# A change to a kernel

A Trainium2 kernel in Tile. Each change is traced through the code before it is run; then its result is given, and at the end why.

## The inputs

From the reference program:

~~~python
D_MODEL = 1024
BATCH = 1
SEQ = 2048
DEPTH = 2
CHUNK = 64
N_EVEN = (DEPTH + 1) // 2
N_ODD = DEPTH // 2
A_WIDTH = D_MODEL // 2
A_HEAD_DIM = 128
A_HEADS = A_WIDTH // A_HEAD_DIM
A_SUB = 8
A_NSUB = CHUNK // A_SUB
B_WIDTH = D_MODEL // 2
B_HEAD_DIM = 64
B_HEADS = B_WIDTH // B_HEAD_DIM
B_DECAY_LORA = 64
B_ICL_LORA = 64
B_VRES_LORA = 32
C_WIDTH = D_MODEL
C_BLOCKS = 4
C_BLOCK_DIM = C_WIDTH // C_BLOCKS
C_CONV = 4
C_POW = 8.0
EVEN_SPLITS = (A_WIDTH, 2 * A_WIDTH, 3 * A_WIDTH, 4 * A_WIDTH, 4 * A_WIDTH + B_WIDTH, 4 * A_WIDTH + 2 * B_WIDTH, 4 * A_WIDTH + 3 * B_WIDTH, 4 * A_WIDTH + 4 * B_WIDTH)
EVEN_COLS = 4 * A_WIDTH + 5 * B_WIDTH
ODD_COLS = 2 * C_WIDTH
DEEPNORM_ALPHA = (2.0 * DEPTH) ** 0.25
DEEPNORM_BETA = (8.0 * DEPTH) ** -0.25
LN_EPS = 1e-5
RMS_EPS = 1e-6
B_GN_EPS = B_HEAD_DIM * 1e-5
kernel_name = 'hybrid_hgrn2_rwkv7_rglru_deepnorm_encoder'
_first_inputs = setup_inputs
_narrow_inputs = setup_inputs
~~~

The reference program's inputs, by name, type and shape:

~~~text
x: float32 [1, 2048, 1024]
c: float32 [1, 1024]
ada_w: float32 [2, 1024, 3072]
ada_b: float32 [2, 3072]
ln_g: float32 [2, 1024]
ln_b: float32 [2, 1024]
ev_w_in: float32 [1, 1024, 4608]
ev_w_out: float32 [1, 1024, 1024]
a_lb_logits: float32 [1, 512]
a_norm_g: float32 [1, 512]
b_mu: float32 [1, 5, 512]
b_w0: float32 [1, 512]
b_w1: float32 [1, 512, 64]
b_w2: float32 [1, 64, 512]
b_a0: float32 [1, 512]
b_a1: float32 [1, 512, 64]
b_a2: float32 [1, 64, 512]
b_kk: float32 [1, 512]
b_ka: float32 [1, 512]
b_rk: float32 [1, 8, 64]
b_gn_g: float32 [1, 512]
b_gn_b: float32 [1, 512]
b_vmu: float32 [0, 512]
b_v0: float32 [0, 512]
b_v1: float32 [0, 512, 32]
b_v2: float32 [0, 32, 512]
od_w_in: float32 [1, 1024, 2048]
od_conv_w: float32 [1, 4, 1024]
od_conv_b: float32 [1, 1024]
od_wa: float32 [1, 4, 256, 256]
od_ba: float32 [1, 4, 256]
od_wx: float32 [1, 4, 256, 256]
od_bx: float32 [1, 4, 256]
od_lam: float32 [1, 1024]
od_w_out: float32 [1, 1024, 1024]
~~~

## The kernel

This version passes the check below. Parts that the changes do not touch are left out, as marked.

~~~python
import math
from contextlib import ExitStack, contextmanager
import numpy as np
import concourse.bacc as bacc
import concourse.bass as bass
import concourse.tile as tile
from concourse import mybir
from concourse.bass_utils import run_bass_kernel_spmd
from concourse.masks import make_identity
from concourse._compat import with_exitstack
F32 = mybir.dt.float32
F32R = mybir.dt.float32r
BF16 = mybir.dt.bfloat16
U8 = mybir.dt.uint8
AF = mybir.ActivationFunctionType
ALU = mybir.AluOpType
AX = mybir.AxisListType
PSUM = bass.MemoryType.PSUM
DRAM = bass.MemoryType.DRAM
P = 128
D = 1024
KT = 8
BLK = 512
SBT = 1024
LEVELS = (32, 16, 8, 4, 2, 1)
ALPHA = math.sqrt(2.0)
DECAY_C = math.exp(-0.5)
INV_STEPS = 6
LN_EXP = "natural_log_exp_and_others"
VEC_FIELDS = (
# ... lines 31 to 36 left out
    ("a0", 4),
    ("kk", 4),
    ("ka", 4),
    ("rk", 4),
# ... lines 41 to 45 left out
    ("bx", 8),
    ("lam", 8),
)
VOFF = {}
# ... lines 50 to 53 left out
NVEC = _o
WO0 = (
    (1, "b_kk", 1), (1, "b_m1", 1), (1, "b_ep", 1), (3, "b_bk", 1), (1, "a_b", 1), (1, "a_e", 1), (1, "a_lf", 1),
    (1, "a_kz", 1), (2, "b_zg", 1), (2, "b_bkt", 1), (2, "b_sv", 2),
)
DBG = {}
@with_exitstack
def tile_encoder(
    ctx: ExitStack,
    tc: tile.TileContext,
    xT: bass.AP,
# ... lines 65 to 69 left out
    ln_b: bass.AP,
    w_ev: bass.AP,
    w_evo: bass.AP,
    w_zT: bass.AP,
# ... lines 74 to 79 left out
):
    nc = tc.nc
    NT = x.shape[0]
    NSB = NT // SBT
    def dbg(name, ap):
        if name in DBG:
            nc.sync.dma_start(DBG[name], ap)
    dram = ctx.enter_context(tc.tile_pool(name="dram", bufs=1, space=DRAM))
    cst = ctx.enter_context(tc.tile_pool(name="cst", bufs=1))
    hp = ctx.enter_context(tc.tile_pool(name="hp", bufs=1))
    wp = ctx.enter_context(tc.tile_pool(name="wp", bufs=4))
    up = ctx.enter_context(tc.tile_pool(name="up", bufs=11))
    sp_ = ctx.enter_context(tc.tile_pool(name="sp", bufs=1))
    pool = [None]
    @contextmanager
    def phase(name):
        before = pool[0]
        with tc.tile_pool(name=name, bufs=1) as p:
            pool[0] = p
            yield
        pool[0] = before
    class _Cur:
        def tile(self, *a, **k):
            return pool[0].tile(*a, **k)
    tp = _Cur()
    ps = ctx.enter_context(tc.tile_pool(name="ps", bufs=1, space=PSUM))
    o_dr = [dram.tile([KT, P, NT], F32, name=f"o_dr{l}") for l in range(2)]
    m_dr = [dram.tile([KT, P, NT], F32, name=f"m_dr{l}") for l in range(2)]
    x1_dr = dram.tile([NT, D], F32, name="x1_dr")
    wf_dr = dram.tile([2, P, KT, P], F32, name="wf_dr")
    gate_dr = [dram.tile([1, D], F32, name=f"gate_dr{l}") for l in range(2)]
    const_phase = phase("start")
    const_phase.__enter__()
    ident = cst.tile([P, P], F32, name="ident")
    make_identity(nc, ident)
    ones = cst.tile([P, 1], F32, name="ones")
    nc.vector.memset(ones, 1.0)
    bones = cst.tile([P, P], F32, name="bones")
    nc.vector.memset(bones, 1.0)
    ones_r = cst.tile([P, P], F32R, name="ones_r")
    nc.vector.tensor_copy(ones_r, bones)
    nc.vector.memset(bones[0:64, 64:128], 0.0)
    nc.vector.memset(bones[64:128, 0:64], 0.0)
    cen = cst.tile([P, P], F32, name="cen")
    nc.vector.scalar_tensor_tensor(out=cen, in0=bones, scalar=-1.0 / 64.0, in1=ident, op0=ALU.mult, op1=ALU.add)
    ident2 = cst.tile([P, 64], F32, name="ident2")
    for i in range(2):
        nc.vector.tensor_copy(ident2[64 * i : 64 * i + 64], ident[64 * i : 64 * i + 64, 64 * i : 64 * i + 64])
    vec = cst.tile([P, NVEC], F32, name="vec")
    nc.sync.dma_start(vec, vecs)
    def V(name, i):
        o = VOFF[name] + i
        return vec[:, o : o + 1]
    def VV(name, n):
        o = VOFF[name]
        return vec[:, o : o + n]
    cond = cst.tile([P, KT], F32, name="cond")
    nc.scalar.activation(cond, VV("c", KT), AF.Silu)
    md = [cst.tile([P, 16], F32, name=f"md{l}") for l in range(2)]
    sh = [m[:, 0:8] for m in md]
    sc1 = [m[:, 8:16] for m in md]
    def mod_add(acc, w, k, first):
        if first:
            nc.vector.tensor_scalar_mul(acc, w, cond[:, k : k + 1])
        else:
            nc.vector.scalar_tensor_tensor(
                out=acc, in0=w, scalar=cond[:, k : k + 1], in1=acc, op0=ALU.mult, op1=ALU.add
            )
    def mod_bias(l, j, pm):
        js = slice(4 * j, 4 * j + 4)
        o = VOFF[f"adb{l}"] + 4 * j
        nc.vector.scalar_tensor_tensor(
            out=md[l][:, js], in0=pm, scalar=0.0 if j < 2 else 1.0, in1=vec[:, o : o + 4], op0=ALU.add, op1=ALU.add
        )
    def mod_cols(l, j, acc, wtile):
        for k in range(KT):
            w = wtile(j, k)
            nc.sync.dma_start(w, ada_w[l, k * P : (k + 1) * P, j * BLK : (j + 1) * BLK])
            mod_add(acc, w, k, first=k == 0)
    def mod_vec(l, j, acc):
        pm = ps.tile([P, 4], F32, name=f"pm{l}_{j}", tag="ta")
        for i in range(4):
            nc.tensor.matmul(pm[:, i : i + 1], acc[:, i * P : (i + 1) * P], ones, start=True, stop=True)
        mod_bias(l, j, pm)
    def mod_gate(l, n, acc):
        pg = ps.tile([P, BLK], F32, name=f"pg{l}_{n}", tag="ta")
        nc.tensor.matmul(pg[0:1], ones, acc, start=True, stop=True)
        gr = up.tile([P, BLK + 3], F32, name=f"gr{l}_{n}", tag="u")[0:1, 0:BLK]
        nc.sync.dma_start(gr, ada_bg[l][:, n * BLK : (n + 1) * BLK])
        nc.vector.scalar_tensor_tensor(out=gr, in0=pg[0:1], scalar=1.0, in1=gr, op0=ALU.add, op1=ALU.add)
        nc.sync.dma_start(gate_dr[l][:, n * BLK : (n + 1) * BLK], gr)
    def mod_start(j):
        acc = [tp.tile([P, BLK], F32, name=f"acc0_{j}_{i}", tag=f"acc{i}", bufs=2) for i in range(2)]
        for k in range(KT):
            w = tp.tile([P, BLK], F32, name=f"adw0_{j}_{k}", tag="adw", bufs=20)
# ... lines 175 to 185 left out
    def x_tile(sb, b, k):
        src = up.tile([P, BLK + 3], F32, name=f"xt{sb}_{b}_{k}", tag="u")[:, 0:BLK]
        t0 = sb * SBT + b * BLK
        nc.sync.dma_start(src, xT[k, :, t0 : t0 + BLK])
        return src
    zw = [tp.tile([P, D], F32, name=f"zw{ct}") for ct in range(4)]
    lw = tp.tile([P, 4, 2, P], F32, name="lw")
# ... lines 193 to 198 left out
    wf = tp.tile([P, 2, KT, P], F32, name="wf")
    for k in range(KT):
        pf = ps.tile([P, 2, P], F32, name=f"pf{k}", tag="mm", bufs=2)
# ... lines 202 to 215 left out
    def late_modulation_steps(l, js):
        wt = ("a_e", "a_lf", "a_w", "a_w")
        for i, j in enumerate(js):
            acc = tp.tile([P, BLK], F32, name=f"acc{l}_{j}", tag=("a_b", "a_kz")[i % 2])
            def wtile(j, k):
                t = wt[k % 4]
                return tp.tile([P, BLK], F32, name=f"adw{l}_{j}_{k}", tag=t, bufs=2 if t == "a_w" else 1)
# ... lines 223 to 228 left out
    smask = cst.tile([P, BLK], BF16, name="smask")
    nc.vector.memset(smask, 1.0)
    nc.vector.memset(smask.rearrange("p (c t) -> p c t", t=64)[:, :, 0:1], 0.0)
    eps_ln = cst.tile([P, 1], F32, name="eps_ln")
    nc.vector.memset(eps_ln, 1e-5)
    eps_rms = cst.tile([P, 1], F32, name="eps_rms")
    nc.vector.memset(eps_rms, 1e-6)
    eps_gn = cst.tile([P, 1], F32, name="eps_gn")
    nc.vector.memset(eps_gn, 64e-5)
    kk_bias = cst.tile([P, 1], F32, name="kk_bias")
    nc.vector.memset(kk_bias, 8.5 * math.log(2.0))
    omu = cst.tile([P, 12], F32, name="omu")
    nc.vector.tensor_scalar(out=omu, in0=VV("mu", 12), scalar1=-1.0, scalar2=1.0, op0=ALU.mult, op1=ALU.add)
    oka = cst.tile([P, 4], F32, name="oka")
    nc.vector.tensor_scalar(out=oka, in0=VV("ka", 4), scalar1=-1.0, scalar2=1.0, op0=ALU.mult, op1=ALU.add)
    bmask = cst.tile([P, P], BF16, name="bmask")
    lmask = cst.tile([P, 6, 32], U8, name="lmask")
    dmask = cst.tile([P, P], U8, name="dmask")
    cv = cst.tile([P, 8], F32, name="cv")
    def mixer_constants():
        tmp = up.tile([P, BLK + 3], F32, name="tmp", tag="u")
# ... lines 250 to 278 left out
        lam = VV("lam", 8)
# ... lines 280 to 293 left out
    def ln_exp_after(ins):
        with tc.issue_after(ins.ins), tc.high_priority():
            nc.scalar.preload_act_table_set(LN_EXP)
    def exact_ln(out, in_, after, **kw):
        with tc.high_priority():
            load = nc.scalar.preload_act_table_set("natural_log")
            tc.add_manual_dep(
                load.ins, after.ins.name,
                mybir.DependencyInfo(mybir.DependencyClass.Sync, mybir.DependencyReason.DATA), reason="exact_ln",
            )
            with tc.issue_after(load.ins):
                ln = nc.scalar.activation(out, in_, AF.Ln, **kw)
        ln_exp_after(ln)
    def split(hi, lo, src, eng=None, hi_eng=None):
        (hi_eng or nc.scalar.copy)(hi, src)
        return (eng or nc.vector).tensor_tensor(out=lo, in0=src, in1=hi.bitcast(F32), op=ALU.subtract)
    def h_tiles(key):
        hi = [[hp.tile([P, BLK], F32R, name=f"hh_{key}_{b}_{k}", tag=f"hh{b}{k}") for k in range(KT)] for b in range(2)]
        lo = [[hp.tile([P, BLK], F32R, name=f"hl_{key}_{b}_{k}", tag=f"hl{b}{k}") for k in range(KT)] for b in range(2)]
        return hi, lo
    def prep_h(l, sb, b, k, xt):
        t0 = sb * SBT + b * BLK
        h = tp.tile([P, BLK], F32, name=f"h{l}_{sb}_{b}_{k}", tag=f"h{b}{k}")
# ... lines 317 to 319 left out
        else:
            if k == 0:
                for j in range(4):
                    xt[j] = tp.tile([P, D], F32, name=f"x1_{sb}_{b}_{j}", tag="x1", bufs=6)
                    nc.sync.dma_start(xt[j], x1_dr[t0 + j * P : t0 + (j + 1) * P, :])
            src = ps.tile([P, BLK], F32, name=f"xp{sb}_{b}_{k}", tag=("oa", "yb")[k % 2])
            for j in range(4):
                nc.tensor.transpose(src[:, j * P : (j + 1) * P], xt[j][:, k * P : (k + 1) * P], ident)
        nc.scalar.activation(h, src, AF.Identity, scale=sc1[l][:, k : k + 1], bias=sh[l][:, k : k + 1])
        return h
    def make_h(l, sb, pre):
        hi, lo = h_tiles(f"h{l}_{sb}")
# ... lines 332 to 345 left out
    def load_w(src, name, nk=KT, raws=None, ahead=0):
        with tc.high_priority(offset=ahead):
            return split_w(src, name, nk, raws)
    def split_w(src, name, nk, raws):
        wh, wl = [], []
        for i in range(2):
            n = min(4, nk - 4 * i)
            if raws is None:
                raw = wp.tile([P, 4, P], F32, name=f"raw_{name}_{i}", tag="raw", bufs=2)[:, 0:n]
# ... lines 355 to 357 left out
            hi = wp.tile([P, 4, P], F32R, name=f"wh_{name}_{i}", tag="wh")
            lo = wp.tile([P, 4, P], F32R, name=f"wl_{name}_{i}", tag="wl")
# ... lines 360 to 363 left out
    def mm3(pt, ah, al, bh, bl, first, last):
        nc.tensor.matmul(pt, ah, bl, start=first, stop=False)
        nc.tensor.matmul(pt, ah, bh, start=False, stop=False)
        nc.tensor.matmul(pt, al, bh, start=False, stop=last)
    def proj_steps(src, name, hs, evac, w=None, ahead=0):
        wh, wl = w or load_w(src, name, ahead=ahead)
        for b in range(2):
            yield from half_steps(wh, wl, name, hs, b, evac)
    def half_steps(wh, wl, name, hs, b, evac):
        pt = ps.tile([P, BLK], F32, name=f"pp_{name}_{b}", tag="mm", bufs=2)
        for k in range(KT):
            mm3(pt, wh[k], wl[k], hs[0][b][k], hs[1][b][k], k == 0, k == KT - 1)
            if k in (1, 3, 5):
                yield
        evac(b, pt)
        yield
    def proj(*a, **k):
        for _ in proj_steps(*a, **k):
            pass
    def proj_start_steps(ws, hs):
        pts = {}
        for half in range(2):
            for i, (name, (wh, wl), evac) in enumerate(ws):
                for b in range(2):
                    if half == 0:
                        pts[i, b] = ps.tile([P, BLK], F32, name=f"pp_{name}_{b}", tag=("mm", "tb")[i], bufs=2)
# ... lines 390 to 396 left out
    def out_weights(l, sb, w_out, tiles):
        plan = dict(raw={}, wo=([[], []], [[], []]))
        def fetch():
            plan["gb"] = [up.tile([P, BLK + 3], F32, name=f"gb{l}_{sb}_{n}", tag="u")[:, 0:BLK] for n in range(2)]
            todo = [(n, k) for n in range(2) for k in range(KT)]
            for t in tiles():
                for i in range(t.shape[1]):
                    n, k = todo.pop(0)
                    plan["raw"][n, k] = t[:, i]
                    nc.sync.dma_start(t[:, i], w_out[k, :, n * BLK : (n + 1) * BLK])
            for n in range(2):
                nc.sync.dma_start(
                    plan["gb"][n], gate_dr[l][:, n * BLK : (n + 1) * BLK].broadcast_to([P, BLK])
                )
        def half(n):
            for k in range(KT):
                hi, lo = (
                    hp.tile([P, BLK], F32R, name=f"h{c}_wo{l}_{sb}_{n}_{k}", tag=f"h{c}{n}{k}") for c in "hl"
                )
                plan["wo"][0][n].append(hi)
                plan["wo"][1][n].append(lo)
                split(
                    hi, lo, plan["raw"][n, k],
                    nc.gpsimd if n and k in (1, 4) else None,
                    nc.vector.tensor_copy if n and k in (3, 6) else None,
                )
        plan.update(fetch=fetch, half=half)
        return plan
    def out_proj(l, sb, plan, src_x, dst, tail, after):
        wo, gb = plan["wo"], plan["gb"]
        rs, ws = {}, {}
        def load(j):
            t0 = sb * SBT + j * P
            nm = f"{l}_{sb}_{j}"
            rs[j] = tp.tile([P, D], F32, name=f"r_{nm}", tag="r", bufs=3)
            nc.sync.dma_start(rs[j], src_x[t0 : t0 + P, :])
            mh, ml = load_w(m_dr[l][0 : KT - 1, :, t0 : t0 + P].rearrange("k p t -> p k t"), f"mx_{nm}", KT - 1, ahead=100)
            tj = slice(j % 4 * P, (j % 4 + 1) * P)
            mh.append(tail[j // 4][0][:, tj])
            ml.append(tail[j // 4][1][:, tj])
            ws[j] = mh, ml
        def half(j, n):
# ... lines 439 to 441 left out
            pt = ps.tile([P, BLK], F32, name=f"po_{nm}_{n}", tag="mm", bufs=2)
# ... lines 443 to 445 left out
            y = tp.tile([P, BLK], F32, name=f"y_{nm}_{n}", tag="y", bufs=2)
# ... lines 447 to 450 left out
        def norm(j):
# ... lines 452 to 454 left out
            st = tp.tile([P, 2, 6], F32, name=f"st_{nm}", tag="st", bufs=2)
            for n in range(2):
                nc.vector.bn_stats(out=st[:, n], in_=r[:, n * BLK : (n + 1) * BLK])
            mv = tp.tile([P, 4], F32, name=f"mv_{nm}", tag="mv", bufs=2)
# ... lines 459 to 474 left out
        lg = tp.tile([P, D], F32, name=f"lg{l}_{sb}", tag="lg")
        nc.sync.dma_start(lg, ln_g[l].broadcast_to([P, D]))
        lb = tp.tile([P, D], F32, name=f"lb{l}_{sb}", tag="lb")
# ... lines 478 to 485 left out
    def gate_steps(l, sb, hs, wsrc, ct0, order, tail, plan):
        def half(name, dt=F32):
            return up.tile([P, BLK + 3], dt, name=f"{name}_{l}_{sb}", tag="u")[:, 0:BLK]
        t0 = sb * SBT
        def tile_evac(n, k, whole):
            go, oi = {}, {}
            def silu_mul(bs):
                for b in bs:
                    silu = nc.scalar.activation(go[b], go[b], AF.Silu)
                if l == 0:
                    ln_exp_after(silu)
                for b in bs:
                    nc.vector.tensor_mul(go[b], go[b], oi[b])
            def evac(b, pt):
                if b == 0 and l == 0:
                    g2 = tp.tile([P, 2, BLK], F32, name=f"go_{l}_{sb}_{k}", tag=("lr", "sgi")[n % 2])
                    go.update({0: g2[:, 0], 1: g2[:, 1]})
                if l:
                    go[b] = half(f"go{k}_{b}")
                nc.scalar.copy(go[b], pt)
                bs = (range(2) if b else ()) if whole else (b,)
                for j in bs:
                    oi[j] = half(f"oi{k}_{j}")
                    nc.sync.dma_start(oi[j], o_dr[l][k, :, t0 + j * BLK : t0 + (j + 1) * BLK])
                if len(bs):
                    silu_mul(bs)
                if k == order[-1]:
                    hl = [half(f"m{i}_{b}", F32R) for i in range(2)]
                    split(hl[0], hl[1], go[b])
                    tail.append(hl)
                else:
                    for j in bs:
                        nc.sync.dma_start(m_dr[l][k, :, t0 + j * BLK : t0 + (j + 1) * BLK], go[j])
            return evac
        for n, k in enumerate(order[:-2]):
            yield from proj_steps(wsrc[ct0(k)], f"g{l}_{sb}_{k}", hs, tile_evac(n, k, True), ahead=100 * l)
        ws = [load_w(wsrc[ct0(k)], f"g{l}_{sb}_{k}", ahead=100 * l) for k in order[-2:]]
        evacs = [tile_evac(KT - 2 + i, k, False) for i, k in enumerate(order[-2:])]
        plan["fetch"]()
        for b in range(2):
            for i in range(2):
                yield from half_steps(*ws[i], f"g{l}_{sb}_{order[KT - 2 + i]}", hs, b, evacs[i])
            plan["half"](b)
    a_state = [None] * 4
    st_tiles = []
    for i in range(1):
        t = cst.tile([P, BLK], F32, name=f"st_{i}")
        nc.gpsimd.memset(t, 0.0)
        st_tiles.append(t)
    def a_steps(hh, sb, b, us):
        q, z, iv = (us[i][b][:, 0:BLK] for i in range(3))
        nm = f"a{hh}_{sb}_{b}"
        def t2k(tag, bufs=1, dt=F32):
            return tp.tile([P, BLK], dt, name=f"{tag}_{nm}", tag=tag, bufs=bufs)
        e = t2k("a_e")
        nc.scalar.activation(e, z, AF.Abs)
        nc.scalar.activation(e, e, AF.Exp, scale=-1.0)
# ... lines 543 to 552 left out
        st = st_tiles[0]
        v128 = lambda t: t.rearrange("p (j two t) -> p j two t", two=2, t=64)
        half = lambda t, h: t.rearrange("p (n two h) -> p n two h", two=2, h=h)
        def decays(li):
            h = LEVELS[li]
            w = tp.tile([P, BLK], F32, name=f"w{li}_{nm}", tag="a_w", bufs=2)
            if h == 1:
                nc.scalar.activation(w, lf, AF.Exp)
            else:
                mid = half(bb, h)[:, :, 0, h - 1 : h].broadcast_to([P, BLK // (2 * h), h])
                nc.vector.tensor_add(half(w, h)[:, :, 0], half(kz, h)[:, :, 0], mid)
                nc.vector.tensor_sub(half(w, h)[:, :, 1], half(bb, h)[:, :, 1], mid)
                nc.scalar.activation(w, w, AF.Exp)
            nc.vector.tensor_mul(half(w, h)[:, :, 1], half(w, h)[:, :, 1], half(q, h)[:, :, 1])
            return kf if h == 1 else w, w
        def scores(lis, ws):
            sc = ps.tile([P, 2, 4, 32], F32, name=f"sc{lis[0]}_{nm}", tag="oa")
# ... lines 570 to 593 left out
        pv = ps.tile([P, BLK], F32, name=f"pv_{nm}", tag="ta")
# ... lines 595 to 602 left out
        sc = ps.tile([P, BLK], F32, name=f"scd_{nm}", tag="ta")
# ... lines 604 to 621 left out
        s6 = ps.tile([64, 4, 64], F32, name=f"s6_{nm}", tag="ta")
# ... lines 623 to 628 left out
        dec = tp.tile([P, 4, 1], F32, name=f"dec_{nm}", tag="a_dec")
        nc.vector.tensor_mul(dec, end(0), end(1))
        yield 2
        pk = ps.tile([P, BLK], F32, name=f"pk_{nm}", tag="ta")
# ... lines 633 to 637 left out
        pst = ps.tile([P, BLK], F32, name=f"pst_{nm}", tag="ta")
# ... lines 639 to 643 left out
        s_out = a_state[hh] = s_in or sp_.tile([P, P], F32, name=f"s_{nm}", tag=f"a_s{hh}")
        states = [s_in] + [sx[:, j * P : (j + 1) * P] for j in range(3)] + [s_out]
        def state_after(j):
            js = slice(j * P, (j + 1) * P)
            if states[j] is None:
                nc.vector.tensor_copy(states[j + 1], pst[:, js])
            else:
                nc.vector.scalar_tensor_tensor(
                    out=states[j + 1], in0=states[j], scalar=dec[:, j], in1=pst[:, js], op0=ALU.mult, op1=ALU.add
                )
# ... lines 654 to 656 left out
        po = ps.tile([P, BLK], F32, name=f"po_{nm}", tag="oa")
        for j in range(4):
            js = slice(j * P, (j + 1) * P)
            nc.tensor.matmul(po[:, js], vt[:, js], st[:, js], start=True, stop=states[j] is None)
            if states[j] is not None:
                nc.tensor.matmul(po[:, js], states[j], qe[:, js], start=False, stop=True)
        state_after(3)
        sq = t2k("a_e")
        nc.scalar.activation(sq, po, AF.Square)
        hi = t2k("a_kz", dt=F32R)
        nc.scalar.activation(hi, po, AF.Square)
        lo = t2k("a_b", dt=F32R)
        nc.vector.tensor_tensor(out=lo, in0=sq, in1=hi.bitcast(F32), op=ALU.subtract)
        yield 2
        pss = ps.tile([P, BLK], F32, name=f"pss_{nm}", tag="ta")
        nc.tensor.matmul(pss, ones_r, hi, start=True, stop=False)
        nc.tensor.matmul(pss, ones_r, lo, start=False, stop=True)
        rs = t2k("a_lf")
        nc.scalar.activation(rs, pss, AF.Ln, scale=1.0 / 128.0, bias=eps_rms)
        nc.scalar.activation(rs, rs, AF.Exp, scale=-0.5)
        o = t2k("a_kz")
        nc.vector.scalar_tensor_tensor(out=o, in0=po, scalar=V("a_norm_g", hh), in1=rs, op0=ALU.mult, op1=ALU.mult)
        t0 = sb * SBT + b * BLK
# ... lines 680 to 682 left out
    for i in range(2):
        t = cst.tile([P, 8, 64], F32, name=f"tt_{i}")
        nc.gpsimd.memset(t, 0.0)
        tt_tiles.append(t)
    tt_count = [0]
    xd = cst.tile([P, 8, 32], F32, name="xd")
    nc.gpsimd.memset(xd, 0.0)
    def rate_steps(p, sb, b, lr, sgi_of):
        sgi = sgi_of[p, b] = tp.tile([P, 2, BLK], F32, name=f"sgi_{p}_{sb}_{b}", tag="sgi")
        w2a2_sb = tp.tile([P, P], F32, name=f"w2a2_{p}_{sb}_{b}", tag="w2a2")
        nc.sync.dma_start(w2a2_sb, w2a2[:, p * P : (p + 1) * P])
        yield 2
        ls = slice(b * BLK, (b + 1) * BLK)
        pws = [ps.tile([P, BLK], F32, name=f"pw_{p}_{sb}_{i}_{b}", tag="tb", bufs=2) for i in range(2)]
        for i in range(2):
            rows = slice(64 * i, 64 * i + 64)
            nc.tensor.matmul(pws[i], w2a2_sb[rows], lr[rows, ls], start=True, stop=True)
        for i, bias in enumerate(("w0", "a0")):
            last = nc.scalar.activation(sgi[:, i], pws[i], AF.Sigmoid, bias=V(bias, p))
        ln_exp_after(last)
    def evac_lerp(key, i, p, dst):
        ct = (0, 16 + 4 * i + p)
        def evac(b, pt):
            u = up.tile([P, BLK + 3], F32, name=f"u_{key}_{b}", tag="u")[:, 0:BLK]
            mu = V("mu", 4 * i + p)
            nc.scalar.activation(u, pt, AF.Identity, scale=omu[:, 4 * i + p : 4 * i + p + 1])
            with tc.high_priority(offset=500):
                nc.vector.scalar_tensor_tensor(
                    out=u[:, 1:BLK], in0=pt[:, 0 : BLK - 1], scalar=mu, in1=u[:, 1:BLK], op0=ALU.mult, op1=ALU.add
# ... lines 712 to 716 left out
            cr = sp_.tile([P, 1], F32, name=f"cr_{key}_{b}", tag=f"cr{ct[1]}", bufs=2)
# ... lines 718 to 721 left out
    def b_steps(p, sb, b, us, sgi_of):
        r, k, v = (us[i][b] for i in range(3))
        sgi = sgi_of[p, b]
        nm = f"b{p}_{sb}_{b}"
        def t2k(tag, bufs=1, dt=F32):
            return tp.tile([P, BLK], dt, name=f"{tag}_{nm}", tag=tag, bufs=bufs)
        v64 = lambda t: t.rearrange("p (c t) -> p c t", t=64)
        ls = slice(b * BLK, (b + 1) * BLK)
        sg = sgi[:, 0]
        icl = sgi[:, 1]
        kkr = t2k("b_kk")
        ep = tp.tile([P, 8, 65], F32, name=f"ep_{nm}", tag="b_ep")
        sq = ep.rearrange("p c t -> p (c t)")[:, 0:BLK]
        nc.scalar.activation(sq, k, AF.Square, scale=V("kk", p))
        nc.scalar.activation(kkr, k, AF.Identity, scale=V("kk", p))
        yield 2
        pss = ps.tile([P, BLK], F32, name=f"pss_{nm}", tag="tb", bufs=2)
        nc.tensor.matmul(pss, bones, sq, start=True, stop=True)
        m = t2k("b_m1")
        mx = nc.vector.tensor_scalar_max(m, pss, 1e-24)
        exact_ln(m, m, mx, scale=131072.0)
        nc.scalar.activation(m, m, AF.Exp, scale=-0.5, bias=kk_bias)
        nc.vector.tensor_mul(kkr, kkr, m)
        cs = sg
        nc.vector.tensor_tensor_scan(out=cs, data0=smask, data1=sg, initial=0.0, op0=ALU.mult, op1=ALU.add)
        nc.gpsimd.memset(ep[:, :, 0:1], 1.0)
        nc.scalar.activation(ep[:, :, 1:65], v64(cs), AF.Exp, scale=-DECAY_C)
        em = t2k("b_m1")
        nc.scalar.activation(em, cs, AF.Exp, scale=DECAY_C)
        lam = tp.tile([P, 8], F32, name=f"lam_{nm}", tag="b_lam", bufs=2)
        nc.gpsimd.tensor_copy(lam, ep[:, :, 64])
        zr = tp.tile([P, 8, 2, 64], F32, name=f"zr_{nm}", tag="b_zr", bufs=2)
        nc.vector.scalar_tensor_tensor(
# ... lines 755 to 757 left out
        bk = tp.tile([P, 8, 3, 64], F32, name=f"bk_{nm}", tag="b_bk")
        bt = kkr
        nc.vector.tensor_mul(bt, kkr, icl)
        nc.vector.tensor_mul(bk[0:64, :, 0], v64(bt)[0:64], v64(em)[0:64])
        nc.vector.tensor_mul(bk[64:128, :, 2], v64(bt)[64:128], v64(em)[64:128])
        nc.scalar.activation(icl, icl, AF.Identity, scale=V("ka", p), bias=oka[:, p : p + 1])
        nc.vector.tensor_mul(icl, icl, k)
        nc.vector.tensor_mul(bk[:, :, 1], v64(icl), v64(em))
        nc.vector.scalar_tensor_tensor(out=icl, in0=r, scalar=V("rk", p), in1=icl, op0=ALU.mult, op1=ALU.mult)
        sc = tp.tile([P, 2, 8, P], F32, name=f"zb_{nm}", tag="b_sc", bufs=2)
        msk = bmask.rearrange("p (o c) -> p o c", o=1).broadcast_to([P, 4, P])
        for c4 in range(2):
            yield (6, 2)[c4]
            pscs = [ps.tile([P, 4, P], F32, name=f"psc_{nm}_{hd}_{c4}", tag="tb", bufs=2) for hd in range(2)]
# ... lines 772 to 783 left out
        ad = dram.tile([8, 8, 16, 16], F32, name=f"ad_{nm}", tag="ad", bufs=2)
# ... lines 785 to 787 left out
        ai = tp.tile([P, 16, 16], F32, name=f"ai_{nm}", tag="b_ai")
# ... lines 789 to 791 left out
        pbn = ps.tile([P, BLK], F32, name=f"pbn_{nm}", tag="tb", bufs=2)
        nc.tensor.matmul(pbn, bones, icl, start=True, stop=True)
        sv = tp.tile([P, 8, 2, 64], F32, name=f"sv_{nm}", tag="b_sv", bufs=2)
        pv = ps.tile([P, 8, 64], F32, name=f"pv_{nm}", tag="tb", bufs=2)
# ... lines 796 to 799 left out
        nc.scalar.copy(sv[64:128, :, 0], pv[64:128])
        bv = t2k("b_bv", 2)
        nc.vector.tensor_mul(bv, v, pbn)
        yield 2
        bkt = tp.tile([P, 2, 8, 64], F32, name=f"bkt_{nm}", tag="b_bkt")
        for hd in range(2):
            hs = slice(64 * hd, 64 * hd + 64)
            pk = ps.tile([P, 8, 64], F32, name=f"pk_{nm}_{hd}", tag="tb", bufs=2)
# ... lines 808 to 812 left out
        zg = tp.tile([P, 8, 2, 64], F32, name=f"zg_{nm}", tag="b_zg")
        pzt = ps.tile([P, 8, 64], F32, name=f"pzt_{nm}", tag="tb", bufs=2)
        pg = ps.tile([P, 8, 64], F32, name=f"pg_{nm}", tag="tb", bufs=2)
# ... lines 816 to 824 left out
        xt = tp.tile([P, 8, 16], F32, name=f"xt_{nm}", tag="b_xt")
        pr = tp.tile([P, 8 * 16], F32, name=f"pr_{nm}", tag="b_pr")
# ... lines 827 to 830 left out
        for i in range(1, 16):
# ... lines 832 to 836 left out
        xd_dr = dram.tile([8, 8, 8, 2, 16], F32, name=f"xd_{nm}", tag="xd", bufs=2)
# ... lines 838 to 844 left out
        xn = tp.tile([P, 8, 32], F32, name=f"xn_{nm}", tag="b_xn")
        nc.vector.transpose(xn, xd)
        x32 = tp.tile([P, 8, 32], F32, name=f"x32_{nm}", tag="b_ai")
        nc.gpsimd.tensor_copy(x32, xd)
        yield INV_STEPS
        plq = ps.tile([P, 8, 16], F32, name=f"plq_{nm}", tag="tb", bufs=2)
        for c in range(8):
            for hb in range(4):
                rb = slice(32 * hb, 32 * hb + 32)
                o_ = 32 * (hb % 2)
                nc.tensor.matmul(
                    plq[rb, c], sc[rb, hb // 2, c, o_ : o_ + 32], xn[rb, c, 0:16], start=True, stop=True
                )
        lq = tp.tile([P, 8, 16], F32, name=f"lq_{nm}", tag="b_pr")
        nc.scalar.copy(lq, plq)
        yield 2
        pzq = ps.tile([P, 8, 16], F32, name=f"pzq_{nm}", tag="tb", bufs=2)
# ... lines 862 to 867 left out
        for hb in range(4):
            nc.scalar.copy(x32[32 * hb : 32 * hb + 16, :, 16:32], pzq[32 * hb : 32 * hb + 16])
        xn = tp.tile([P, 8, 32], F32, name=f"xm_{nm}", tag="b_xn")
        nc.vector.transpose(xn, x32)
        tt = tt_tiles[tt_count[0] % 2]
        tt_count[0] += 1
        for hb in range(4):
            rs_ = slice(32 * hb, 32 * hb + 32)
            o_ = 32 * (hb % 2)
            nc.gpsimd.tensor_copy(tt[rs_, :, o_ : o_ + 32], x32[rs_])
        yield 2
        plx = ps.tile([P, 8, 32], F32, name=f"plx_{nm}", tag="tb", bufs=2)
        for c in range(8):
            for hd in range(2):
                r0 = slice(64 * hd, 64 * hd + 32)
                r1 = slice(64 * hd + 32, 64 * hd + 64)
                nc.tensor.matmul(plx[r1, c], sc[r0, hd, c, 32:64], xn[r0, c], start=True, stop=True)
        lx = tp.tile([P, 8, 32], F32, name=f"lx_{nm}", tag="b_xn")
        for hd in range(2):
# ... lines 887 to 889 left out
        pz = ps.tile([P, 8, 32], F32, name=f"pz_{nm}", tag="tb", bufs=2)
        for c in range(8):
            for hd in range(2):
                r0 = slice(64 * hd, 64 * hd + 32)
                r1 = slice(64 * hd + 32, 64 * hd + 64)
                nc.tensor.matmul(pz[r0, c], lx[r1, c], x32[r1, c], start=True, stop=True)
        for hd in range(2):
            r0 = slice(64 * hd, 64 * hd + 32)
            nc.scalar.copy(tt[r0, :, 32:64], pz[r0])
        wt = tp.tile([P, 8, 64], F32, name=f"wt_{nm}", tag="b_wt")
        yield 2
        for c4 in range(2):
            cs4 = slice(4 * c4, 4 * c4 + 4)
            pw = ps.tile([P, 4, 2, 64], F32, name=f"pwv_{nm}_{c4}", tag=("yb", "cg")[c4])
# ... lines 904 to 914 left out
        for c4 in range(2):
            cs4 = slice(4 * c4, 4 * c4 + 4)
            pm = ps.tile([P, 4, 2, 64], F32, name=f"pmq_{nm}_{c4}", tag=("yb", "cg")[c4])
# ... lines 918 to 928 left out
        st = tp.tile([P, 7, 64], F32, name=f"sb_{nm}", tag="b_st")
        pn = ps.tile([P, 8, 64], F32, name=f"pn_{nm}", tag="cg")
        for c in range(8):
            for hd, hs in hds:
                nc.tensor.matmul(
                    pn[hs, c], bkt[:, hd, c], sv[:, c, hd], start=c == 0, stop=True, skip_group_check=True
                )
        s_new = sp_.tile([P, 64], F32, name=f"s_{nm}", tag=f"b_s{p}", bufs=2)
        states = [b_state[p]] + [st[:, c] for c in range(7)] + [s_new]
        b_state[p] = s_new
        for c in range(8):
            if states[c] is not None:
                for hd, hs in hds:
                    nc.tensor.matmul(
                        pn[hs, c], sc[hs, 0, c, 0:64], states[c][hs], start=False, stop=True, skip_group_check=True
                    )
            nc.vector.tensor_scalar_mul(states[c + 1], pn[:, c], lam[:, c : c + 1])
            yield 1
        py = ps.tile([P, 8, 64], F32, name=f"py_{nm}", tag="yb")
# ... lines 948 to 952 left out
        for c in range(8):
            if states[c] is not None:
                for hd, hs in hds:
                    nc.tensor.matmul(
                        py[hs, c], states[c][hs], sc[hs, 1, c, 0:64], start=False, stop=True, skip_group_check=True
                    )
        zf = sc.rearrange("p h c t -> p (h c t)")
        yp = py.rearrange("p c t -> p (c t)")
        sq = zf[:, 0:BLK]
        nc.scalar.activation(sq, yp, AF.Square)
        yield 2
        pvr = ps.tile([P, BLK], F32, name=f"pvr_{nm}", tag="cg")
        nc.tensor.matmul(pvr, bones, sq, start=True, stop=True)
        rs = zf[:, BLK : 2 * BLK]
        nc.scalar.activation(rs, pvr, AF.Ln, scale=1.0 / 64.0, bias=eps_gn)
        nc.scalar.activation(rs, rs, AF.Exp, scale=-0.5)
        y = zf[:, 2 * BLK : 3 * BLK]
        nc.vector.scalar_tensor_tensor(out=y, in0=yp, scalar=V("gn_g", p), in1=rs, op0=ALU.mult, op1=ALU.mult)
        nc.vector.scalar_tensor_tensor(out=y, in0=y, scalar=V("gn_b", p), in1=bv, op0=ALU.add, op1=ALU.add)
        t0 = sb * SBT + b * BLK
        nc.sync.dma_start(o_dr[0][4 + p, :, t0 : t0 + BLK], y)
    c_state = [None] * 8
    def mix_c(g, sb, us):
        wh, wl = load_w(w_gate[g], f"wg{sb}_{g}", ahead=100)
        nm = f"c{g}_{sb}"
        xc = tp.tile([P, 2, SBT], F32, name=f"xc_{nm}", tag="c_x")
        gr = tp.tile([P, 2, SBT], F32, name=f"gr_{nm}", tag="c_gr")
        gi = tp.tile([P, 2, SBT], F32, name=f"gi_{nm}", tag="c_gi")
        for b in range(2):
# ... lines 982 to 984 left out
            for i in range(2):
# ... lines 986 to 988 left out
                nc.scalar.activation(
                    x_, u[:, 3 : BLK + 3], AF.Identity, scale=V("conv_w", 24 + ct), bias=V("conv_b", ct)
                )
                for w in range(3):
# ... lines 993 to 996 left out
                hi = tp.tile([P, BLK], F32R, name=f"xh{i}_{nm}_{b}", tag=f"c_h{i}", bufs=2)
                lo = tp.tile([P, BLK], F32R, name=f"xl{i}_{nm}_{b}", tag=f"c_l{i}", bufs=2)
                split(hi, lo, x_)
                xh.append(hi)
                xl.append(lo)
            for i in range(2):
                ct = 2 * g + i
                for gt, t in enumerate((gr, gi)):
                    pt = ps.tile([P, BLK], F32, name=f"pg_{nm}_{b}_{i}_{gt}", tag="tb", bufs=2)
# ... lines 1006 to 1012 left out
        th = tp.tile([P, 2, SBT], F32, name=f"th_{nm}", tag="c_th")
        nc.scalar.activation(th, gr, AF.Tanh, scale=-1.0)
# ... lines 1015 to 1019 left out
        for i in range(2):
            ct = 2 * g + i
            h = tp.tile([P, SBT], F32, name=f"hc{i}_{nm}", tag="c_o", bufs=2)
# ... lines 1023 to 1026 left out
            cs = sp_.tile([P, 1], F32, name=f"cs{i}_{nm}", tag=f"c_s{ct}", bufs=2)
# ... lines 1028 to 1031 left out
    def evac_u(key, ct, nshift, dst):
        def evac(b, pt):
            u = up.tile([P, BLK + 3], F32, name=f"u_{key}_{b}", tag="u")
            nc.scalar.copy(u[:, nshift : nshift + BLK], pt)
            if nshift:
                prev = carry.get(ct)
                if prev is None:
                    nc.gpsimd.memset(u[:, 0:nshift], 0.0)
                else:
                    nc.gpsimd.tensor_copy(u[:, 0:nshift], prev)
                cr = sp_.tile([P, nshift], F32, name=f"cr_{key}_{b}", tag=f"cr{nshift}_{ct[1]}", bufs=2)
                nc.gpsimd.tensor_copy(cr, u[:, BLK : BLK + nshift])
                carry[ct] = cr
            dst[b] = u
        return evac
    def low_rank(sb, hs, lr, w_first):
        l2 = [None, None]
        def evac_shift(b, pt):
            l2[b] = up.tile([P, BLK + 3], F32, name=f"l2_{sb}_{b}", tag="u")[:, 0 : BLK + 1]
            nc.scalar.copy(l2[b][:, 1 : BLK + 1], pt)
            if "lora" not in carry:
                nc.gpsimd.memset(l2[b][:, 0:1], 0.0)
            else:
                nc.gpsimd.tensor_copy(l2[b][:, 0:1], carry["lora"])
            lc = sp_.tile([P, 1], F32, name=f"lc_{sb}_{b}", tag="lc", bufs=2)
            nc.gpsimd.tensor_copy(lc, l2[b][:, BLK : BLK + 1])
            carry["lora"] = lc
        def evac(b, pt):
            lrb = lr[:, b * BLK : (b + 1) * BLK]
            nc.vector.tensor_sub(lrb, pt, l2[b][:, 1 : BLK + 1])
            nc.vector.tensor_add(lrb, lrb, l2[b][:, 0:BLK])
            nc.scalar.activation(lrb[0:64], lrb[0:64], AF.Tanh)
# ... lines 1064 to 1068 left out
    def mix0(sb, hs, w_first):
        lr = tp.tile([P, SBT], F32, name=f"lr{sb}", tag="lr")
        sgi_of, tail = {}, []
        plan = out_weights(0, sb, w_evo, lambda: [
            tp.tile([P, n, BLK], F32, name=f"wo0_{sb}_{i}", tag=tag, bufs=bufs)
            for i, (n, tag, bufs) in enumerate(WO0)
        ])
        ub = [[[None, None] for _ in range(3)] for _ in range(4)]
        ua = [[[None, None] for _ in range(3)] for _ in range(4)]
        def projections():
            yield from low_rank(sb, hs, lr, w_first)
            for g in range(4):
                for i in range(3):
                    key = f"b{sb}_{i}_{g}"
                    yield from proj_steps(w_ev[16 + 4 * i + g], key, hs, evac_lerp(key, i, g, ub[g][i]))
                for i in (1, 2, 0):
                    ct = 4 * i + g
                    key = f"a{sb}_{ct}"
                    yield from proj_steps(w_ev[ct], key, hs, evac_u(key, (0, ct), 0, ua[g][i]))
            yield from gate_steps(
                0, sb, hs, w_ev, lambda k: 12 + k if k < 4 else 28 + k, (0, 1, 2, 4, 5, 6, 3, 7), tail, plan
            )
        tasks = []
        if sb == 0:
            tasks.append((18, late_modulation_steps(0, (4, 5))))
        if sb == NSB - 1:
            tasks.append((18 if NSB > 1 else 36, late_modulation_steps(1, range(6))))
        for g in range(4):
            for b in range(2):
                early = 4 if g == 3 and b else 0
                tasks.append((34 + 48 * g + 24 * b - early, rate_steps(g, sb, b, lr, sgi_of)))
                tasks.append((40 + 48 * g + 24 * b - early, (g, b, b_steps, ub)))
                tasks.append((64 + 48 * g + 24 * b, (g, b, a_steps, ua)))
        tasks = [[at, task] for at, task in tasks]
        steps = projections()
        now = 0
        with tc.manual_schedule(engines={nc.tensor.engine}):
            while tasks or steps is not None:
                if steps is not None and next(steps, "end") == "end":
                    steps = None
                now += 1
                for entry in list(tasks):
                    if entry[0] > now:
                        continue
# ... lines 1113 to 1116 left out
                    if wait is None:
                        tasks.remove(entry)
                    else:
                        entry[0] = now + wait
        return tail, plan
    def mix1(sb, hs, w_first):
        for g in range(4):
# ... lines 1124 to 1130 left out
            mix_c(g, sb, us)
        tail = []
        plan = out_weights(1, sb, w_odo, lambda: [
            tp.tile([P, 4, BLK], F32, name=f"wo1_{sb}_{tag}", tag=tag) for tag in ("c_x", "c_gr", "c_gi", "c_th")
# ... lines 1135 to 1140 left out
    for i, (l, sb) in enumerate(order):
# ... lines 1142 to 1147 left out
        hs = make_h(l, sb, pre)
# ... lines 1149 to 1157 left out
        def after(j):
            if i + 1 < len(order):
                tp_out, pool[0] = pool[0], pre_pool
                for n in range(16) if NSB == 1 and j == 7 else () if NSB == 1 else (2 * j, 2 * j + 1):
                    b, k = n // KT, n % KT
                    pre[b, k] = prep_h(*order[i + 1], b, k, xt)
                pool[0] = tp_out
# ... lines 1165 to 1205 left out
        w_ev=tiles(i["ev_w_in"][0]),
# ... lines 1207 to 1214 left out
def kernel(**inputs):
    arrays = lay_out({k: np.asarray(v) for k, v in inputs.items()})
    nc = bacc.Bacc("TRN2", target_bir_lowering=False, num_devices=1, dynamic_dma_scratch_size=1024)
    aps = [
        nc.dram_tensor(f"in_{n}_dram", a.shape, mybir.dt.from_np(a.dtype), kind="ExternalInput").ap()
# ... lines 1220 to 1222 left out
    out = nc.dram_tensor("out_0_dram", (nt, D), F32, kind="ExternalOutput").ap()
# ... lines 1224 to 1228 left out
~~~

## The check

Each version is built for the chip and then run in the instruction-level simulator with its race detector on. The run must end, and the outputs must be finite and agree with the reference within bounds. A version can fail by a data race, a semaphore race, a deadlock, NaN or inf, wrong values, a read of memory that it has not written, or a refusal by the build. The simulator fills memory that was never written with NaN and refuses most reads of bytes that still belong to an earlier tile. Tile gives a tile its slot at its first write; tiles of one tag take their slots in the order in which the code first writes them, while other ready work may be reordered; a deadlock over slots is found when the kernel is built.

## Change 1, to the kernel above

~~~diff
--- before.py
+++ after.py
@@ -53,8 +53,8 @@
     _o += _w
 NVEC = _o
 WO0 = (
-    (1, "b_kk", 1), (1, "b_m1", 1), (1, "b_ep", 1), (3, "b_bk", 1), (1, "a_b", 1), (1, "a_e", 1), (1, "a_lf", 1),
-    (1, "a_kz", 1), (2, "b_zg", 1), (2, "b_bkt", 1), (2, "b_sv", 2),
+    (1, "b_kk", 1), (1, "b_m1", 1), (1, "b_ep", 1), (3, "b_bk", 1), (2, "b_zg", 1), (2, "b_bkt", 1),
+    (2, "b_sv", 2), (2, "b_sv", 2), (1, "b_bv", 2), (1, "b_bv", 2),
 )
 DBG = {}
 @with_exitstack
@@ -88,7 +88,7 @@
     cst = ctx.enter_context(tc.tile_pool(name="cst", bufs=1))
     hp = ctx.enter_context(tc.tile_pool(name="hp", bufs=1))
     wp = ctx.enter_context(tc.tile_pool(name="wp", bufs=4))
-    up = ctx.enter_context(tc.tile_pool(name="up", bufs=11))
+    up = ctx.enter_context(tc.tile_pool(name="up", bufs=15))
     sp_ = ctx.enter_context(tc.tile_pool(name="sp", bufs=1))
     pool = [None]
     @contextmanager
@@ -114,12 +114,14 @@
     make_identity(nc, ident)
     ones = cst.tile([P, 1], F32, name="ones")
     nc.vector.memset(ones, 1.0)
-    bones = cst.tile([P, P], F32, name="bones")
+    bones = tp.tile([P, P], F32, name="bones")
     nc.vector.memset(bones, 1.0)
     ones_r = cst.tile([P, P], F32R, name="ones_r")
     nc.vector.tensor_copy(ones_r, bones)
     nc.vector.memset(bones[0:64, 64:128], 0.0)
     nc.vector.memset(bones[64:128, 0:64], 0.0)
+    bones_r = cst.tile([P, P], F32R, name="bones_r")
+    nc.vector.tensor_copy(bones_r, bones)
     cen = cst.tile([P, P], F32, name="cen")
     nc.vector.scalar_tensor_tensor(out=cen, in0=bones, scalar=-1.0 / 64.0, in1=ident, op0=ALU.mult, op1=ALU.add)
     ident2 = cst.tile([P, 64], F32, name="ident2")
@@ -687,6 +689,9 @@
     tt_count = [0]
     xd = cst.tile([P, 8, 32], F32, name="xd")
     nc.gpsimd.memset(xd, 0.0)
+    def head_sums(out, hi, lo):
+        nc.tensor.matmul(out, bones_r, hi, start=True, stop=False)
+        nc.tensor.matmul(out, bones_r, lo, start=False, stop=True)
     def rate_steps(p, sb, b, lr, sgi_of):
         sgi = sgi_of[p, b] = tp.tile([P, 2, BLK], F32, name=f"sgi_{p}_{sb}_{b}", tag="sgi")
         w2a2_sb = tp.tile([P, P], F32, name=f"w2a2_{p}_{sb}_{b}", tag="w2a2")
@@ -733,10 +738,14 @@
         ep = tp.tile([P, 8, 65], F32, name=f"ep_{nm}", tag="b_ep")
         sq = ep.rearrange("p c t -> p (c t)")[:, 0:BLK]
         nc.scalar.activation(sq, k, AF.Square, scale=V("kk", p))
+        hi = t2k("b_m1", dt=F32R)
+        nc.scalar.activation(hi, k, AF.Square, scale=V("kk", p))
+        lo = t2k("b_bk", dt=F32R)
+        nc.vector.tensor_tensor(out=lo, in0=sq, in1=hi.bitcast(F32), op=ALU.subtract)
         nc.scalar.activation(kkr, k, AF.Identity, scale=V("kk", p))
         yield 2
         pss = ps.tile([P, BLK], F32, name=f"pss_{nm}", tag="tb", bufs=2)
-        nc.tensor.matmul(pss, bones, sq, start=True, stop=True)
+        head_sums(pss, hi, lo)
         m = t2k("b_m1")
         mx = nc.vector.tensor_scalar_max(m, pss, 1e-24)
         exact_ln(m, m, mx, scale=131072.0)
@@ -764,6 +773,8 @@
         nc.vector.tensor_mul(icl, icl, k)
         nc.vector.tensor_mul(bk[:, :, 1], v64(icl), v64(em))
         nc.vector.scalar_tensor_tensor(out=icl, in0=r, scalar=V("rk", p), in1=icl, op0=ALU.mult, op1=ALU.mult)
+        bn = t2k("b_kk", dt=F32R), t2k("b_m1", dt=F32R)
+        split(*bn, icl)
         sc = tp.tile([P, 2, 8, P], F32, name=f"zb_{nm}", tag="b_sc", bufs=2)
         msk = bmask.rearrange("p (o c) -> p o c", o=1).broadcast_to([P, 4, P])
         for c4 in range(2):
@@ -790,7 +801,7 @@
         nc.sync.dma_start(ai.rearrange("p s t -> p (s t)"), src)
         yield 2
         pbn = ps.tile([P, BLK], F32, name=f"pbn_{nm}", tag="tb", bufs=2)
-        nc.tensor.matmul(pbn, bones, icl, start=True, stop=True)
+        head_sums(pbn, *bn)
         sv = tp.tile([P, 8, 2, 64], F32, name=f"sv_{nm}", tag="b_sv", bufs=2)
         pv = ps.tile([P, 8, 64], F32, name=f"pv_{nm}", tag="tb", bufs=2)
         for c in range(8):
@@ -828,12 +839,15 @@
         nc.gpsimd.memset(xt, 0.0)
         for q in range(2):
             nc.gpsimd.memset(xt.rearrange("p n i -> p (n i)")[64 * q : 64 * q + 64, q:128:18], 1.0)
+        yield 1
         for i in range(1, 16):
             n = i // 2 + 1
             pv_ = pr[:, 0 : n * (i + 1)].rearrange("p (n j) -> p n j", j=i + 1)
             av = ai[:, 0 : i + 1, i].rearrange("p (o j) -> p o j", o=1).broadcast_to([P, n, i + 1])
             nc.vector.tensor_mul(pv_, xt[:, 0:n, 0 : i + 1], av)
             nc.vector.tensor_reduce(out=xt[:, 0:n, i], in_=pv_, axis=AX.X, op=ALU.add)
+            if i == 9:
+                yield 1
         xd_dr = dram.tile([8, 8, 8, 2, 16], F32, name=f"xd_{nm}", tag="xd", bufs=2)
         for q in range(2):
             nc.sync.dma_start(xd_dr[:, :, :, q].rearrange("kb c n j -> (kb c) n j"), xt[64 * q : 64 * q + 64])
@@ -846,7 +860,7 @@
         nc.vector.transpose(xn, xd)
         x32 = tp.tile([P, 8, 32], F32, name=f"x32_{nm}", tag="b_ai")
         nc.gpsimd.tensor_copy(x32, xd)
-        yield INV_STEPS
+        yield INV_STEPS - 2
         plq = ps.tile([P, 8, 16], F32, name=f"plq_{nm}", tag="tb", bufs=2)
         for c in range(8):
             for hb in range(4):
@@ -868,14 +882,15 @@
         for hb in range(4):
             nc.scalar.copy(x32[32 * hb : 32 * hb + 16, :, 16:32], pzq[32 * hb : 32 * hb + 16])
         xn = tp.tile([P, 8, 32], F32, name=f"xm_{nm}", tag="b_xn")
-        nc.vector.transpose(xn, x32)
+        with tc.high_priority(offset=300):
+            nc.vector.transpose(xn, x32)
         tt = tt_tiles[tt_count[0] % 2]
         tt_count[0] += 1
         for hb in range(4):
             rs_ = slice(32 * hb, 32 * hb + 32)
             o_ = 32 * (hb % 2)
             nc.gpsimd.tensor_copy(tt[rs_, :, o_ : o_ + 32], x32[rs_])
-        yield 2
+        yield 4
         plx = ps.tile([P, 8, 32], F32, name=f"plx_{nm}", tag="tb", bufs=2)
         for c in range(8):
             for hd in range(2):
@@ -926,7 +941,7 @@
             )
             nc.vector.tensor_add(sc[:, 1, cs4, 0:64], pm[:, :, 1], zr[:, cs4, 1])
         yield 2
-        st = tp.tile([P, 7, 64], F32, name=f"sb_{nm}", tag="b_st")
+        st = tp.tile([P, 8, 64], F32, name=f"sb_{nm}", tag="b_st")
         pn = ps.tile([P, 8, 64], F32, name=f"pn_{nm}", tag="cg")
         for c in range(8):
             for hd, hs in hds:
@@ -942,7 +957,8 @@
                     nc.tensor.matmul(
                         pn[hs, c], sc[hs, 0, c, 0:64], states[c][hs], start=False, stop=True, skip_group_check=True
                     )
-            nc.vector.tensor_scalar_mul(states[c + 1], pn[:, c], lam[:, c : c + 1])
+            with tc.high_priority(offset=300):
+                nc.vector.tensor_scalar_mul(states[c + 1], pn[:, c], lam[:, c : c + 1])
             yield 1
         py = ps.tile([P, 8, 64], F32, name=f"py_{nm}", tag="yb")
         for c in range(8):
@@ -960,9 +976,13 @@
         yp = py.rearrange("p c t -> p (c t)")
         sq = zf[:, 0:BLK]
         nc.scalar.activation(sq, yp, AF.Square)
+        hi = t2k("b_wt", dt=F32R)
+        nc.scalar.activation(hi, yp, AF.Square)
+        lo = t2k("b_st", dt=F32R)
+        nc.vector.tensor_tensor(out=lo, in0=sq, in1=hi.bitcast(F32), op=ALU.subtract)
         yield 2
         pvr = ps.tile([P, BLK], F32, name=f"pvr_{nm}", tag="cg")
-        nc.tensor.matmul(pvr, bones, sq, start=True, stop=True)
+        head_sums(pvr, hi, lo)
         rs = zf[:, BLK : 2 * BLK]
         nc.scalar.activation(rs, pvr, AF.Ln, scale=1.0 / 64.0, bias=eps_gn)
         nc.scalar.activation(rs, rs, AF.Exp, scale=-0.5)
@@ -1086,7 +1106,7 @@
                     key = f"a{sb}_{ct}"
                     yield from proj_steps(w_ev[ct], key, hs, evac_u(key, (0, ct), 0, ua[g][i]))
             yield from gate_steps(
-                0, sb, hs, w_ev, lambda k: 12 + k if k < 4 else 28 + k, (0, 1, 2, 4, 5, 6, 3, 7), tail, plan
+                0, sb, hs, w_ev, lambda k: 12 + k if k < 4 else 28 + k, (0, 1, 2, 4, 5, 6, 7, 3), tail, plan
             )
         tasks = []
         if sb == 0:
@@ -1098,7 +1118,7 @@
                 early = 4 if g == 3 and b else 0
                 tasks.append((34 + 48 * g + 24 * b - early, rate_steps(g, sb, b, lr, sgi_of)))
                 tasks.append((40 + 48 * g + 24 * b - early, (g, b, b_steps, ub)))
-                tasks.append((64 + 48 * g + 24 * b, (g, b, a_steps, ua)))
+                tasks.append((76 + 48 * g + 24 * b, (g, b, a_steps, ua)))
         tasks = [[at, task] for at, task in tasks]
         steps = projections()
         now = 0
~~~

### Trace

1. The diff, hunk by hunk.
- `WO0`: drops the four `a_*` tags, adds a second `b_sv` and two `b_bv` entries.
- `up`: `bufs` 11 to 15, tag `u`.
- `bones` moves from `cst` to the `start` phase pool; `bones_r` (F32R) is added in `cst`.
- `head_sums`: two accumulating F32R matmuls.
- `b_steps`, first sum: `hi` in `b_m1`, `lo` in `b_bk`.
- `b_steps`, bonus sum: a pair in `b_kk` and `b_m1`, consumed at `pbn`.
- Yields: +1, +1 at `i == 9`, `INV_STEPS - 2`, 2 to 4.
- Priority contexts around the second transpose and the state multiply.
- `st` becomes 8 by 64; the last sum uses `b_wt` and `b_st`.
- Layer 0 gate order: `..., 6, 3, 7` becomes `..., 6, 7, 3`.
- `a_steps` starts at 76 instead of 64.

2. `WO0` count. `fetch` pops one of 16 (n, k) pairs per BLK slice. Old: 1+1+1+3+4+2+2+2 = 16. New: 1+1+1+3+2+2+2+2+1+1 = 16. Shapes: `b_zg`, `b_bkt` and `b_sv` hold 1024 floats, or 2 BLK; `b_bv` holds 1 BLK; `b_bk` holds 1536, or 3. All fit their slots, and each two-buffer tag gets two tiles. The list is neither short nor long.

3. `bones`. `tp` resolves to the pool of `phase("start")`, entered above. The memsets, the `ones_r` copy, the corner clears, the `bones_r` copy and the read by `cen` follow in that order. `ones_r` is copied before the corners are cleared, `bones_r` after, so `bones_r` holds the two-block pattern. Every printed late matmul with `bones` is replaced. Left-out lines, in `mixer_constants` among others, might read it; nothing is assumed about them.

4. `head_sums(pss, hi, lo)`. Both operands are F32R in SBUF, the output is [P, 512] fp32, one bank of 2 KiB. `start=True` then `start=False` is one group; the Trainium skill's PSUM page says the first clears the bits and overwrites, and the second adds where they are set. `lo = sq - hi` has `sq` written by the same Square into `ep`'s bytes. Is `b_m1` reused too soon? `m`'s first write, `tensor_scalar_max(m, pss, ...)`, needs `pss` and so comes after the matmuls that release `hi`. `bk` takes the `b_bk` slot later, after `lo` is read. No cycle.

5. The bonus pair. `hi` in `b_kk` needs `kkr` released; its last printed reads are the two `v64(bt)` multiplies, traced earlier. `lo` in `b_m1` needs `em` released after `bk[:, :, 1]`. `split` reads finished `icl`. The matmul at `pbn` comes after `yield 6`, `yield 2`, `yield 2`. The next `b_steps` starts about 24 steps later, well after. It closes on `head_sums(pbn, *bn)`.

6. The last sum. `hi` in `b_wt`: `wt` is made before the two `pw` rounds, and `hi` after `py`. `lo` in `b_st` is as large as the widened `st`: 8*64 = 512 floats. `st` is read by the `py` matmuls; `lo` depends on `sq`, which reads `py`. The PE work that frees `st` is earlier, so no wait runs backwards. `state_after`-style indices are unchanged: `st[:, c] for c in range(7)`.

7. Yields. Printed yields put `b_steps` at roughly 40 steps or a few more. The last one starts at 40+144+24-4 = 204. With 8 steps per projection and 48 per group, the gates begin near 208, and `fetch` comes after six projections, near 256. Its `b_*` tiles are therefore traced after the last `b_steps` tiles. `a_steps` (3, 1) starts at 76+144+24 = 244 and may run past `fetch`; the `a_*` tags are no longer in `WO0`, so that overlap takes no slot from it. The yields inside `a_steps` are partly left out, so its end is not known exactly.

8. Tag `u`. Delaying `a_steps` by 12 steps keeps about three more input tiles alive (4 steps per tile), and four slots are added. The space total cannot be formed, since many tiles are left out; growth is 4*515*4 = 8240 bytes for `up` plus 256 for `st`, with `bones_r` adding 512 in `cst`.

9. The gate order. Why should 3 come last? Head 3 of `o_dr[0]` is now written latest. What else depends on which k is last? `tile_evac` says `if k == order[-1]:` split `go[b]` into `tail`, `else:` DMA to `m_dr[l][k, ...]`. By hand for layer 0, `sb` = 0:
- k = 0, 1, 2, 4, 5, 6: `whole` is True, both halves go to `m_dr[0][k]` at b = 1.
- k = 7: `whole` is False, each b goes to `m_dr[0][7]`.
- k = 3: equals `order[-1]`, each b goes to `tail` only.
So `m_dr[0][3]` gets no write.

10. The reader. `out_proj.load(j)` reads `m_dr[l][0 : KT - 1, :, t0 : t0 + P]`, planes 0 to 6, then does `mh.append(tail[j // 4][0][:, tj])` as the eighth operand. Before the change the tail was k = 7, planes 0 to 6 were all written, and position 7 matched. Now j = 0 reads planes 0, 1, 2, 3, 4, 5, 6, and plane 3 has never been written, while written plane 7 is not read. The same holds for j = 4, j = 7 and every `sb`, since each token range is separate. `m_dr` is a `bufs=1` DRAM tile named once per layer, and its only printed writer is the `else` branch. The diff alters neither the slice nor the appended position.

11. Could plane 3 be filled elsewhere? `load`, `tile_evac` and `gate_steps` are printed whole, and neither branch writes it. Even with finite bytes there, head 3's values would multiply weight rows k = 7, since `plan["raw"][n, k]` comes from `w_out[k]`. The order is fixed by construction and not by a schedule.

12. Weighing. The buffer reuse, F32R sums and yields close on the printed lines. The certain fault is in the first layer 0 output projection: a load from a DRAM plane that no instruction wrote. Its bytes are the simulator's NaN fill; wrong pairing of rows ranks below. The forecast is a failure by a read of never-written memory.

Verdict before the run: it reads memory that it has not written, or goes out of bounds (chance of passing: 3 in 100).

### Result

The version produced NaN or inf.

~~~text
NonfiniteError: m_dr0_77 has 16384 nan elements, 25%
~~~

## Trying a fix

Steps 9 and 10 found it. `m_dr0_77` is the layer 0 `m_dr` tile; 16384 is one 128 by 128 plane, and 25% fits the first four-plane load, planes 0 to 3. A repair must fill plane 3 and keep activations paired with weights, with head 3 still last.

~~~diff
--- before.py
+++ after.py
@@ -399,5 +399,5 @@
     def out_weights(l, sb, w_out, tiles):
         plan = dict(raw={}, wo=([[], []], [[], []]))
-        def fetch():
+        def fetch(last):
             plan["gb"] = [up.tile([P, BLK + 3], F32, name=f"gb{l}_{sb}_{n}", tag="u")[:, 0:BLK] for n in range(2)]
             todo = [(n, k) for n in range(2) for k in range(KT)]
@@ -406,5 +406,6 @@
                     n, k = todo.pop(0)
                     plan["raw"][n, k] = t[:, i]
-                    nc.sync.dma_start(t[:, i], w_out[k, :, n * BLK : (n + 1) * BLK])
+                    row = {last: KT - 1, KT - 1: last}.get(k, k)
+                    nc.sync.dma_start(t[:, i], w_out[row, :, n * BLK : (n + 1) * BLK])
             for n in range(2):
                 nc.sync.dma_start(
@@ -518,5 +519,6 @@
                 else:
                     for j in bs:
-                        nc.sync.dma_start(m_dr[l][k, :, t0 + j * BLK : t0 + (j + 1) * BLK], go[j])
+                        slot = order[-1] if k == KT - 1 else k
+                        nc.sync.dma_start(m_dr[l][slot, :, t0 + j * BLK : t0 + (j + 1) * BLK], go[j])
             return evac
         for n, k in enumerate(order[:-2]):
@@ -524,5 +526,5 @@
         ws = [load_w(wsrc[ct0(k)], f"g{l}_{sb}_{k}", ahead=100 * l) for k in order[-2:]]
         evacs = [tile_evac(KT - 2 + i, k, False) for i, k in enumerate(order[-2:])]
-        plan["fetch"]()
+        plan["fetch"](order[-1])
         for b in range(2):
             for i in range(2):
~~~

Block 7 now fills plane 3, so planes 0 to 6 are all written. Weight position 3 loads row 7 and position 7 loads row 3, matching the tail. An order that ends in 7 changes nothing. No tile, slot or byte is added. The left-out matmul lines likely pair both lists by one index. The main risk is a later fault, in the delayed `a_steps` of the second block or in the values, hidden by the NaN. Chance of passing: 84 in 100.

The patched version passed the check.

The pass confirms that every plane the slice reads is written and that activations and weight rows pair within bounds; the patched version was not run on a chip. It cures the fault and keeps the whole change; the load of planes 0 to 3 now also depends on block 7's write, which it needs. "A repair must fill plane 3" is too strong: `load` could instead read planes 0 to 2 and 4 to 7. One index for both lists was guessed at left-out lines. The weight-row hunk was not tested alone.

## Why change 1 failed

The deciding rule comes from the code: what `out_proj` loads, what it appends and the weight rows must name the same blocks in the same positions. Before the change that held only because `order[-1]` was `KT - 1`, the one plane that the fixed slice leaves out. A chip would be harmed too, since it would read whatever bytes lie in plane 3 and multiply head 3's values by the rows for k = 7 (not run).

The trace in hindsight. The forecast was right about the cause. The check reported it as NaN elements, not as a read of never-written memory, though step 12 did name the NaN fill.

Steps 9 and 10 decided it, by running the order by hand and comparing it with the slice in `load`. One count is incomplete: step 8 adds 512 bytes to `cst` for `bones_r` but leaves out that `bones`, of the same size, leaves `cst`, so the two cancel there. Recounted and found to hold: 16 slices in both `WO0` lists, 8240 bytes of tile data per partition for `up` (8320 once each slot is padded to a multiple of 32 bytes), and starts at 204 and 244.

The patched version keeps all of the change's edits, the gate order included, so the doubts about F32R sums, tag reuse, yields, space and unseen reads of `bones` close for this check. Steps 3, 7 and 8 rested partly on left-out lines. The wrong pairing of rows in step 11 was a real second half of the fault: filling plane 3 alone would have left it, and the patched version also swaps the weight rows.

To carry over. When a change reorders a list whose last entry takes a different path, check which planes each branch writes against the fixed slice and the appended operand that the consumer reads, and check that each position still meets the weight rows of its own block.
